# A change to a kernel

A Trainium2 kernel in raw Bass. Each change is traced through the code before it is run; then its result is given, and at the end why.

## The inputs

From the reference program:

~~~python
D_MODEL = 1024
BATCH = 1
SEQ = 128
DEPTH = 2
DEC_BATCH = 1
DEC_SEQ = 256
PAST_LEN = 128
F32 = jnp.float32
NEG = -1e30
GRID_W = 64
HEAD_DIM = 64
SCALE = HEAD_DIM ** -0.5
ROPE_BASE = 10000.0
EPS = 1e-6
HG_HEADS = 4
HG_DK = 64
HG_DV = 64
HG_W = HG_HEADS * HG_DK
HG_CHUNK = 16
WIN_HEADS = 6
WIN_KV = 2
WIN = 128
POOL_GROUPS = 4
POOL_GC = 64
POOL_W = POOL_GROUPS * POOL_GC
POOL_SIZES = (2, 4, 8, 16)
NA_HEADS = 4
NA_KH = 8
NA_KW = 16
NA_QW = 16
NA_SPAN = NA_QW + NA_KW
QBLK = 128
N_BRANCH = 4
BRANCH_W = (HG_W, WIN_HEADS * HEAD_DIM, POOL_W, NA_HEADS * HEAD_DIM)
MIX_W = sum(BRANCH_W)
IN_SIZES = (HG_W, HG_W, HG_W, HG_W, HG_W,
            WIN_HEADS * HEAD_DIM, WIN_KV * HEAD_DIM, WIN_KV * HEAD_DIM,
            POOL_W,
            NA_HEADS * HEAD_DIM, NA_HEADS * HEAD_DIM, NA_HEADS * HEAD_DIM)
IN_COLS = sum(IN_SIZES)
N_EXPERTS = 32
TOP_K = 4
D_EXPERT = 256
D_SHARED = 256
ROUTED_SCALE = 2.5
MOE_BLK = 128
~~~

The reference program's inputs, by name, type and shape:

~~~text
x_prompt: float32 [1, 128, 1024]
x_sample: float32 [1, 256, 1024]
cache_win_k: float32 [1, 2, 128, 2, 64]
cache_win_v: float32 [1, 2, 128, 2, 64]
cache_na_k: float32 [1, 2, 128, 4, 64]
cache_na_v: float32 [1, 2, 128, 4, 64]
state_hgrn: float32 [1, 2, 2, 4, 64, 64]
c: float32 [1, 1024]
c_ctx: float32 [1024]
w_mod: float32 [2, 1024, 6144]
b_mod: float32 [2, 6144]
norm1_g: float32 [2, 1024]
norm2_g: float32 [2, 1024]
w_in: float32 [2, 1024, 2944]
w_mgate: float32 [2, 1024, 4096]
b_mgate: float32 [2, 4096]
hg_lb: float32 [2, 2, 256]
hg_onorm: float32 [2, 64]
win_qn: float32 [2, 64]
win_kn: float32 [2, 64]
win_sink: float32 [2, 6]
pool_w: float32 [2, 4, 64, 64]
pool_scale: float32 [2, 256]
na_qn: float32 [2, 64]
na_kn: float32 [2, 64]
na_rpb: float32 [2, 4, 15, 31]
w_branch: float32 [2, 1152, 1024]
w_out: float32 [2, 1024, 1024]
w_router: float32 [2, 1024, 32]
b_router: float32 [2, 32]
w_eg: float32 [2, 32, 1024, 256]
w_eu: float32 [2, 32, 1024, 256]
w_ed: float32 [2, 32, 256, 1024]
w_sg: float32 [2, 1024, 256]
w_su: float32 [2, 1024, 256]
w_sd: float32 [2, 256, 1024]
~~~

## The kernel

This version passes the check below. Parts that the changes do not touch are left out, as marked.

~~~python
import concourse.bass as bass
from concourse import mybir
from contextlib import ExitStack
F32 = mybir.dt.float32
ALU = mybir.AluOpType
ACT = mybir.ActivationFunctionType
AX = mybir.AxisListType
P = 128
D = 1024
KC = D // P
T = 384
NT = T // P
DEPTH = 2
HD = 64
SCALE = HD ** -0.5
EPS = 1e-6
NEG = -1e30
CH = 16
TC = P // CH
NCH = T // CH
NH = 10
NE = 32
DE = 256
TOPK = 4
ROUTED_SCALE = 2.5
SLOT = KC * 512
NSLOT = 4
NBANK = 4
PADU = 416
UPOS = (8, 152, 280)
NATW = 1664
SROW = 26
SM = {}
# ... lines 34 to 38 left out
SMW = _at
CN = {}
_at = 0
for _n, _w in (("ident", 128), ("onesD", 128), ("blk64", 128), ("mask0", 128), ("mask1", 128), ("chunk", TC),
               ("first", 2 * T), ("nmask", HD), ("wmask", 2 * T), ("cos", 2 * HD), ("sin", 2 * HD),
               ("inv", 2 * PADU), ("eps", 1)):
    CN[_n] = (_at, _at + _w)
    _at += _w
CNW = _at
class Cursor:
    def __init__(self, n):
        self.n, self.at = n, 0
    def next(self):
        i = self.at
        self.at = (i + 1) % self.n
        return i
    def restart(self):
        self.at = 0
def head_place(i):
    if i < 6:
        g = i // 3
        return i % 3, 3, 0, 64 * g, 768 + 64 * g, 64 * g, 2 + i // 2, 64 * (i % 2)
    h = i - 6
    return 4 + h // 2, 6 + h // 2, 1 + h // 2, 64 * (h % 2), 1408 + 64 * h, 128 + 64 * h, 7 + h // 2, 64 * (h % 2)
BRANCH_CHUNKS = ((0, 1), (2, 3, 4), (5, 6), (7, 8))
PROJ = [[(1, 0, 128), (1, 128, 128), (1, 256, 128), (1, 384, 128)],
# ... lines 65 to 69 left out
def nat_col(c):
    if c < 1024:
        return c - 768
    return c - 1280 + 256 if c < 1920 else c - 2176 + 896
def build(nc, A, O):
    ctx = ExitStack()
    with ctx:
        def sb(name, shape):
            return ctx.enter_context(nc.sbuf_tensor(name, shape, F32))
        def sem(name):
            return ctx.enter_context(nc.semaphore(name))
        slots = [sb(f"slot{i}", [P, SLOT]) for i in range(NSLOT)]
        xT = sb("xT", [P, KC, T])
        hT = sb("hT", [P, KC, T])
        nat = sb("nat", [P, NT, NATW])
        qT = sb("qT", [P, 2, T])
        sig = [sb("sigF", [P, 2, T]), sb("sigB", [P, 2, T])]
# ... lines 87 to 98 left out
        scT = sb("scT", [P, KC, 2])
        mT = sb("mT", [P, 6, KC, 2])
        modA = sb("modA", [P, 2, KC, 2])
        rstd = sb("rstd", [P, T])
        lb = sb("lb", [P, DEPTH, 4])
        lbw = sb("lbw", [P, 8, 4])
        lbl = sb("lbl", [P, 2, 4])
        small = sb("small", [P, 64])
        sbig = sb("softmax_small", [P, 64])
        sc = sb("sc", [P, NT, NE])
        sbr = sb("sbr", [P, NT, NE + TOPK])
        rep = sb("rep", [P, NT, NE + TOPK])
        top8 = sb("top8", [P, NT, 8])
        gate = sb("gate", [P, NT, NE])
        arena = sb("arena", [P, 11600])
        used = [0]
        def new_phase():
            used[0] = 0
        def ar(*shape):
            n = 1
            for s in shape:
                n *= s
            a = arena[:, used[0]:used[0] + n]
            used[0] += n
            assert used[0] <= 11600, used[0]
            if len(shape) == 2:
                return a.rearrange("p (a b) -> p a b", b=shape[1])
            if len(shape) == 3:
                return a.rearrange("p (a b c) -> p a b c", b=shape[1], c=shape[2])
            return a
        QE, KE, QX, L, C, DD = (ar(2, T) for _ in range(6))
        S = ar(2, SROW, HD)
        kdN = ar(NT, 256)
        VX = ar(4, TC * HD)
# ... lines 133 to 152 left out
        si = [ar(DE), ar(DE)]
        aa = [ar(DE), ar(DE)]
        aT = [ar(2, P), ar(2, P)]
        acc = nat[:, :, 0:D]
        vb = [ctx.enter_context(nc.psum_tensor(f"vb{i}", [P, 512], F32)) for i in range(NBANK)]
        ab = [ctx.enter_context(nc.psum_tensor(f"ab{i}", [P, 512], F32)) for i in range(NBANK)]
        def c_(name):
            return con[:, CN[name][0]:CN[name][1]]
        def s_(name):
            return sm[:, SM[name][0]:SM[name][1]]
        ident = c_("ident")
        vfull = [sem(f"vfull{i}") for i in range(NBANK)]
        vfree = [sem(f"vfree{i}") for i in range(NBANK)]
# ... lines 166 to 213 left out
        hid_full = [sem("hid_full0"), sem("hid_full1")]
        si_ready = sem("si_ready")
        a_ready = sem("a_ready")
        at_ready = sem("at_ready")
        acc_ready = sem("acc_ready")
        y_ready = sem("y_ready")
        y_stored = sem("y_stored")
        block = ctx.enter_context(nc.Block())
        @block.sync
        def _(sp):
            sp.dma_start(con[:, :], A["con"]).then_inc(start_in, 16)
            sp.dma_start(cT[:, :, :], A["cT"]).then_inc(c_loaded, 16)
            sp.dma_start(xT[:, :, :], A["xT"]).then_inc(start_in, 16)
            cur = Cursor(NSLOT)
            def load(parts):
                s = cur.next()
                sp.wait_ge(freed[s], 1).then_inc(freed[s], -1)
                for dst, src in parts(slots[s]):
                    sp.dma_start(dst, src).then_inc(loaded[s], 32 // len(parts(slots[s])))
            with sp.Fori(0, DEPTH) as l:
                cur.restart()
                def layer(name):
                    return A[name][bass.ds(l, 1)].rearrange("l a b -> (l a) b")
                for b in range(12):
                    load(lambda s: [(s[:, :].rearrange("p (c n) -> p c n", c=KC),
                                     layer("w_mod").rearrange("(p c) n -> p c n", c=KC)[:, :, 512 * b:512 * b + 512])])
                    if b == NSLOT - 1:
                        sp.wait_ge(layer_done, 1).then_inc(layer_done, -1)
                        for dst, name in ((sm[:, :], "sm"), (kcT[:, :, :].rearrange("p a b -> p (a b)"), "kcT"),
                                          (vc[:, :], "vc"), (s0[:, :, :].rearrange("p a b -> p (a b)"), "s0"),
                                          (poolw[:, :, :].rearrange("p a b -> p (a b)"), "poolw")):
                            sp.dma_start(dst, A[name][bass.ds(l, 1)].rearrange("l p n -> (l p) n"))\
                                .then_inc(params_in, 16)
                        sp.dma_start(wr[:, :, :], A["w_router"][bass.ds(l, 1)].rearrange("l (p c) n -> (l p) c n", c=KC))\
                            .then_inc(params_in, 16)
                for b in range(6):
                    w = min(512, 2944 - 512 * b)
                    load(lambda s: [(s[:, 0:KC * w].rearrange("p (c n) -> p c n", c=KC),
                                     layer("w_in").rearrange("(p c) n -> p c n", c=KC)[:, :, 512 * b:512 * b + w])])
                for nb in range(4):
                    load(lambda s: [(s[:, 0:9 * 256].rearrange("p (c n) -> p c n", c=9),
                                     layer("w_branch").rearrange("(c p) n -> p c n", c=9)[:, :, 256 * nb:256 * nb + 256])])
                    for half in range(2):
                        load(lambda s: [(s[:, 2048 * k:2048 * (k + 1)].rearrange("p (c n) -> p c n", c=KC),
                                         layer("w_mgate").rearrange("(p c) n -> p c n", c=KC)[
                                             :, :, D * (2 * half + k) + 256 * nb:D * (2 * half + k) + 256 * nb + 256])
                                        for k in range(2)])
                for half in range(2):
                    load(lambda s: [(s[:, :].rearrange("p (c n) -> p c n", c=4),
                                     layer("w_out")[512 * half:512 * half + 512, :].rearrange("(c p) n -> p c n", c=4))])
                load(lambda s: [(s[:, :].rearrange("p (c n) -> p c n", c=KC)[:, :, DE * k:DE * k + DE],
                                 layer(w).rearrange("(p c) n -> p c n", c=KC)) for k, w in enumerate(("w_sg", "w_su"))])
                load(lambda s: [(s[:, 0:2048].rearrange("p (c n) -> p c n", c=2),
                                 layer("w_sd").rearrange("(c p) n -> p c n", c=2))])
                with sp.Fori(0, NE // 2) as j:
                    for k in range(2):
                        def expert(name):
                            return A[name][bass.ds(l * NE + 2 * j + k, 1)].rearrange("l a b -> (l a) b")
                        load(lambda s: [(s[:, :].rearrange("p (c n) -> p c n", c=KC)[:, :, DE * i:DE * i + DE],
                                         expert(w).rearrange("(p c) n -> p c n", c=KC))
                                        for i, w in enumerate(("w_eg", "w_eu"))])
                        load(lambda s: [(s[:, 0:2048].rearrange("p (c n) -> p c n", c=2),
                                         expert("w_ed").rearrange("(c p) n -> p c n", c=2))])
            sp.wait_ge(y_ready, 1).then_inc(y_ready, -1)
            sp.dma_start(O["yT"], xT[:, :, :]).then_inc(y_stored, 16)
            sp.wait_ge(y_stored, 16)
        @block.tensor
        def _(pe):
            v, a, sl = Cursor(NBANK), Cursor(NBANK), Cursor(NSLOT)
            release = []
            def mm(out, lhsT, rhs, start, stop):
                i = nc.tensor.matmul(out, lhsT, rhs, start=start, stop=stop, skip_group_check=True)
                if release:
                    i.then_inc(freed[release.pop(0)], 1)
                return i
            def group(ring, body):
                b = ring.next()
                banks, full, free = (vb, vfull, vfree) if ring is v else (ab, afull, afree)
                pe.wait_ge(free[b], 1).then_inc(free[b], -1)
                last = body(banks[b])
                last.then_inc(full[b], 1)
            def slot():
                s = sl.next()
                pe.wait_ge(loaded[s], 32).then_inc(loaded[s], -32)
                return s, slots[s]
            def flush():
                while release:
                    pe.drain().then_inc(freed[release.pop(0)], 1)
            def run(out, pairs):
                for k, (x, y) in enumerate(pairs):
                    last = mm(out, x, y, k == 0, k == len(pairs) - 1)
                return last
            def trans(bank, blocks):
                for k, x in enumerate(blocks):
                    last = nc.tensor.transpose(bank[:, P * k:P * k + P], x, ident)
                return last
            def norm():
                pe.wait_ge(sq_ready, 1).then_inc(sq_ready, -1)
                group(a, lambda o: run(o[:, 0:T], [(c_("onesD"), sq[:, c, :]) for c in range(KC)]))
                pe.wait_ge(h_ready, 1).then_inc(h_ready, -1)
            def wview(w, c=KC):
                return w[:, 0:c * (SLOT // c)].rearrange("p (c n) -> p c n", c=c)
            def job_g(k, w, t):
                b = k % 2
                pe.wait_ge(vfree[b], 1).then_inc(vfree[b], -1)
                run(vb[b][:, :], [(hT[:, c, P * t:P * t + P], wview(w)[:, c, :]) for c in range(KC)])\
                    .then_inc(hid_full[b], 1)
            def job_d(j, w):
                pe.wait_ge(a_ready, 1).then_inc(a_ready, -1)
                group(a, lambda o: trans(o, [aa[j % 2][:, P * f:P * f + P] for f in range(2)]))
                pe.wait_ge(at_ready, 1).then_inc(at_ready, -1)
                wd = w[:, 0:2048].rearrange("p (c n) -> p c n", c=2)
                for n in range(2):
                    pe.wait_ge(vfree[2 + n], 1).then_inc(vfree[2 + n], -1)
                    run(vb[2 + n][:, :], [(aT[j % 2][:, f, :], wd[:, f, 512 * n:512 * n + 512]) for f in range(2)])\
                        .then_inc(vfull[2 + n], 1)
            def experts(n):
                pend = None
                k = 0
                for _ in range(n):
                    sg, wg = slot()
                    sd = None
                    for t in range(NT):
                        job_g(k, wg, t)
                        if t == NT - 1:
                            release.append(sg)
                        if pend is not None:
                            job_d(*pend[:2])
                            if pend[2] is not None:
                                release.append(pend[2])
                        if sd is None:
                            sd, wdn = slot()
                        pend = (k, wdn, sd if t == NT - 1 else None)
                        k += 1
                job_d(*pend[:2])
                release.append(pend[2])
                flush()
            for s in range(NSLOT):
                pe.sem_inc(freed[s], 1)
            pe.wait_ge(silu_c_ready, 1).then_inc(silu_c_ready, -1)
            with pe.Fori(0, DEPTH):
                v.restart(), a.restart(), sl.restart()
# ... lines 356 to 390 left out
                            def ds(o):
                                for h2 in range(2):
                                    h = 2 * pr + h2
                                    last = mm(o[64 * h2:64 * h2 + 64, :], kdN[:, t, 64 * h:64 * h + 64], VX[:, h, :],
                                              True, True)
                                return last
# ... lines 397 to 442 left out
                        def s(o):
                            mm(o[:, 0:256], qkT[q, qc, P * t:P * t + P], qkT[q, kc, P:T], True, True)
                            return mm(o[:, 256:T], qkT[q, qc, P * t:P * t + P], kcT[q, cc, :], True, True)
# ... lines 446 to 491 left out
                def router(o):
                    for t in range(NT):
                        last = run(o[:, NE * t:NE * t + NE], [(hT[:, c, P * t:P * t + P], wr[:, c, :]) for c in range(KC)])
                    return last
                group(a, router)
                v.restart(), a.restart()
                experts(1)
                with pe.Fori(0, NE // 2):
                    v.restart(), a.restart()
                    experts(2)
                pe.wait_ge(acc_ready, 1).then_inc(acc_ready, -1)
                v.restart()
                for c in range(KC):
                    group(v, lambda o: trans(o, [acc[:, t, c:D:KC] for t in range(NT)]))
        @block.scalar
        def _(act):
            a = Cursor(NBANK)
            f = nc.scalar.activation
            def empty(body):
                b = a.next()
                act.wait_ge(afull[b], 1).then_inc(afull[b], -1)
                body(ab[b]).then_inc(afree[b], 1)
            def tell(s):
                act.drain().then_inc(s, 1)
            for b in range(NBANK):
                act.sem_inc(afree[b], 1)
            act.wait_ge(c_loaded, 16).then_inc(c_loaded, -16)
            f(scT[:, :, :], cT[:, :, :], ACT.Silu).then_inc(silu_c_ready, 1)
            with act.Fori(0, DEPTH) as l:
                a.restart()
                act.wait_ge(f_ready, 1).then_inc(f_ready, -1)
                f(lbw[:, 1:3, :], lbw[:, 1:3, :], ACT.Exp).then_inc(logf_ready, 1)
                def square():
                    act.wait_ge(x_ready, 1).then_inc(x_ready, -1)
                    f(sq[:, :, :], xT[:, :, :], ACT.Square).then_inc(sq_ready, 1)
                    empty(lambda o: f(rstd[:, :], o[:, 0:T], ACT.Sqrt, bias=c_("eps")))
                    tell(root_ready)
# ... lines 529 to 598 left out
                for nb in range(4):
                    for b in range(4):
                        for n in range(2):
                            act.wait_ge(gb_free, 1).then_inc(gb_free, -1)
                            col = b * KC + 2 * nb + n
                            empty(lambda o: f(gb[k % 2], o[:, 0:T], ACT.Sigmoid, bias=s_("bmg")[:, col:col + 1]))
                            tell(gb_ready)
                            k += 1
                square()
                empty(lambda o: f(sc[:, :, :], o[:, 0:NT * NE].rearrange("p (a b) -> p a b", b=NE), ACT.Sigmoid))
                tell(sc_ready)
                a.restart()
                def silus(j):
                    act.wait_ge(hid_full[j % 2], 1).then_inc(hid_full[j % 2], -1)
                    f(si[j % 2], vb[j % 2][:, 0:DE], ACT.Silu).then_inc(si_ready, 1)
                def transposed(j):
                    empty(lambda o: f(aT[j % 2], o[:, 0:DE].rearrange("p (a b) -> p a b", b=P), ACT.Copy))
                    tell(at_ready)
                def experts(n):
                    for j in range(NT * n + 1):
                        if j < NT * n:
                            silus(j)
                        if j > 0:
                            transposed(j - 1)
                experts(1)
                with act.Fori(0, NE // 2):
                    a.restart()
                    experts(2)
        @block.vector
        def _(dve):
            v = Cursor(NBANK)
            vec = nc.vector
            def settle():
                dve.drain()
            def tell(s):
                dve.drain().then_inc(s, 1)
            def empty(body):
                b = v.next()
                dve.wait_ge(vfull[b], 1).then_inc(vfull[b], -1)
                body(vb[b]).then_inc(vfree[b], 1)
# ... lines 639 to 643 left out
                dve.sem_inc(gb_free, 1)
            vec.memset(uT[:, :, :], 0.0)
            vec.memset(sbr[:, :, :], NEG)
            dve.wait_ge(start_in, 32).then_inc(start_in, -32)
            tell(x_ready)
            with dve.Fori(0, DEPTH) as l:
                v.restart()
                dve.wait_ge(params_in, 96).then_inc(params_in, -96)
# ... lines 652 to 696 left out
                    def padded(o):
                        vec.tensor_copy(uT[:, k, 8:8 + P], o[:, 0:P])
                        return vec.tensor_copy(uT[:, k, 152:152 + 256], o[:, P:T])
# ... lines 700 to 711 left out
                    vec.tensor_tensor_scan(flat(C), c_("first"), flat(L), 0.0, ALU.mult, ALU.add)
# ... lines 713 to 809 left out
                for c0, kb, qn, kn, nq in ((256, 640, "wqn", "wkn", 6), (896, 1152, "nqn", "nkn", 4)):
                    X = nat[:, :, c0:c0 + 512]
# ... lines 812 to 831 left out
                for t in range(NT):
                    X = nat[:, t, 256:768]
                    if t > 0:
                        R = tmp[:, 0:512]
# ... lines 836 to 847 left out
                        X = R
# ... lines 849 to 909 left out
                def residual(s):
                    for c in range(KC):
                        def add(o):
                            vec.scalar_tensor_tensor(xT[:, c, 0:P], o[:, 0:P], mT[:, s, c, 0:1], xT[:, c, 0:P],
                                                     ALU.mult, ALU.add)
                            return vec.scalar_tensor_tensor(xT[:, c, P:T], o[:, P:T], mT[:, s, c, 1:2], xT[:, c, P:T],
                                                            ALU.mult, ALU.add)
                        empty(add)
                    tell(x_ready)
# ... lines 919 to 928 left out
                for t in range(NT):
                    vec.match_replace(rep[:, t, :], top8[:, t, :], sbr[:, t, :], -3e38)
                settle()
                vec.scalar_tensor_tensor(gate[:, :, :], rep[:, :, 0:NE], -2e30, sc[:, :, :], ALU.is_lt, ALU.mult)
                settle()
                vec.reduce_sum(small[:, 48:51], gate[:, :, :], axis=AX.X)
                settle()
                vec.reciprocal(small[:, 52:55], small[:, 48:51])
                settle()
                for t in range(NT):
                    vec.tensor_scalar(gate[:, t, :], gate[:, t, :], small[:, 52 + t:53 + t], ROUTED_SCALE, ALU.mult, ALU.mult)
                settle()
                dve.wait_ge(kv_stored, 64).then_inc(kv_stored, -64)
                def weighted(j, g):
                    dve.wait_ge(si_ready, 1).then_inc(si_ready, -1)
                    vec.scalar_tensor_tensor(aa[j % 2], vb[j % 2][:, DE:2 * DE], g, si[j % 2], ALU.mult, ALU.mult)\
                        .then_inc(vfree[j % 2], 1)
                    tell(a_ready)
                def summed(t, first):
                    for n in range(2):
                        dst = acc[:, t, 512 * n:512 * n + 512]
                        dve.wait_ge(vfull[2 + n], 1).then_inc(vfull[2 + n], -1)
                        if first:
                            i = vec.tensor_copy(dst, vb[2 + n][:, :])
                        else:
                            i = vec.tensor_tensor(dst, vb[2 + n][:, :], dst, ALU.add)
                        i.then_inc(vfree[2 + n], 1)
                def experts(n, gate_of, first):
                    for j in range(NT * n + 1):
                        if j < NT * n:
                            weighted(j, gate_of(j // NT, j % NT))
                        if j > 0:
                            summed((j - 1) % NT, first)
                    settle()
                experts(1, lambda e, t: 1.0, True)
                with dve.Fori(0, NE // 2) as j:
                    v.restart()
                    experts(2, lambda e, t: gate[:, t, bass.ds(2 * j + e, 1)], False)
                v.restart()
                tell(acc_ready)
                residual(5)
                tell(layer_done)
            tell(y_ready)
            dve.wait_ge(fin_stored, 16).then_inc(fin_stored, -16)
_OUTS = [("yT", (P, KC, T)), ("wk", (DEPTH, P, 128)), ("wv", (DEPTH, P, 128)), ("nk", (DEPTH, P, 256)),
         ("nv", (DEPTH, P, 256)), ("fin", (DEPTH, P, 256))]
def constants():
    import numpy as np
    con = np.zeros((P, CNW), np.float32)
    def put(name, x):
        con[:, CN[name][0]:CN[name][1]] = np.asarray(x, np.float32).reshape(P, -1)
# ... lines 980 to 997 left out
    inv = (10000.0 ** (-np.arange(16) / 16)).astype(np.float32)
    cos = np.zeros((256, 4, 16), np.float32)
    sin = np.zeros((256, 4, 16), np.float32)
    for half, pos in enumerate((t // 64, t % 64)):
# ... lines 1002 to 1006 left out
    cnt = np.zeros((4, PADU), np.float32)
# ... lines 1008 to 1013 left out
        both[64 * (g % 2):64 * (g % 2) + 64, g // 2] = cnt[g]
    put("inv", both)
    put("eps", np.full((P, 1), EPS))
    return con
def kernel(**inputs):
    import numpy as np
    import concourse.bacc as bacc
    from concourse.bass_utils import run_bass_kernel_spmd as run
    a = {k: np.asarray(v) for k, v in inputs.items()}
    L_ = DEPTH
    def pc(x):
        return x.reshape(x.shape[:-1] + (P, KC))
    def cp(x):
        return np.swapaxes(x.reshape(x.shape[:-1] + (-1, P)), -1, -2)
    def rows(x):
        return np.broadcast_to(x[:, None, :], (L_, P, x.shape[-1]))
    x = np.concatenate([a["x_prompt"][0], a["x_sample"][0]], axis=0)
    h = {"con": constants(),
         "xT": np.transpose(pc(x), (1, 2, 0)),
         "cT": np.stack([pc(a["c_ctx"]), pc(a["c"][0])], axis=-1)}
    wm = a["w_mod"].reshape(L_, D, 6, P, KC)
    h["w_mod"] = np.swapaxes(wm, -1, -2).reshape(L_, D, 6 * D)
    bm = a["b_mod"].reshape(L_, 6, P, KC).transpose(0, 2, 1, 3)
    sink = np.concatenate([a["win_sink"], np.full((L_, 4), NEG, np.float32)], axis=1)
    h["sm"] = np.concatenate([
        pc(a["norm1_g"]), pc(a["norm2_g"]),
        np.repeat(bm.reshape(L_, P, 48), 2, axis=-1),
        cp(a["b_mgate"]),
        np.tile(a["hg_onorm"], (1, 2))[:, :, None],
        cp(a["pool_scale"]),
        rows(a["b_router"]), rows(a["win_qn"]), rows(a["win_kn"]), rows(a["na_qn"]), rows(a["na_kn"]), rows(sink),
        np.broadcast_to(cp(a["hg_lb"]).transpose(2, 0, 1, 3).reshape(1, P, 8), (L_, P, 8)),
    ], axis=2)
    kw = a["cache_win_k"][0].transpose(0, 2, 3, 1).reshape(L_, P, P)
    kn = a["cache_na_k"][0].transpose(0, 2, 3, 1).reshape(L_, 2, P, P).transpose(0, 2, 1, 3).reshape(L_, P, 256)
    h["kcT"] = np.concatenate([kw, kn], axis=2)
    h["vc"] = np.concatenate([a["cache_win_v"][0].reshape(L_, P, P), a["cache_na_v"][0].reshape(L_, P, 256)], axis=2)
    h["s0"] = a["state_hgrn"][0].reshape(L_, 2, 2, 2, HD, HD).transpose(0, 3, 4, 1, 2, 5).reshape(L_, P, 256)
    h["poolw"] = a["pool_w"].reshape(L_, 2, 2, HD, HD).transpose(0, 2, 3, 1, 4).reshape(L_, P, P)
    h["rpb"] = a["na_rpb"][:, :, ::-1, ::-1].reshape(L_, 4, 465)
    for k in ("w_in", "w_mgate", "w_branch", "w_out", "w_router", "w_sg", "w_su", "w_sd"):
        h[k] = a[k]
    for k in ("w_eg", "w_eu", "w_ed"):
        h[k] = a[k].reshape((L_ * NE,) + a[k].shape[2:])
    nc = bacc.Bacc("TRN2", target_bir_lowering=False, num_devices=1)
    arrays, A, O = {}, {}, {}
    for k, arr in h.items():
        arr = np.ascontiguousarray(arr)
        arrays["in_" + k] = arr
        A[k] = nc.dram_tensor("in_" + k, arr.shape, mybir.dt.from_np(arr.dtype), kind="ExternalInput").ap()
    for k, shape in _OUTS:
        O[k] = nc.dram_tensor("out_" + k, shape, F32, kind="ExternalOutput").ap()
    build(nc, A, O)
    r = run(nc, [arrays], core_ids=[0]).results[0]
    o = {k: r["out_" + k] for k, _ in _OUTS}
    y = np.transpose(o["yT"], (2, 0, 1)).reshape(T, D)
    fin = o["fin"].reshape(L_, 2, HD, 2, 2, HD).transpose(0, 3, 4, 1, 2, 5).reshape(1, L_, 2, 4, HD, HD)
    return (y[None, 0:P], y[None, P:T],
            o["wk"].reshape(1, L_, P, 2, HD), o["wv"].reshape(1, L_, P, 2, HD),
            o["nk"].reshape(1, L_, P, 4, HD), o["nv"].reshape(1, L_, P, 4, HD), fin)
~~~

## The check

Each version is built for the chip and then run in the instruction-level simulator with its race detector on. The run must end, and the outputs must be finite and agree with the reference within bounds. A version can fail by a data race, a semaphore race, a deadlock, NaN or inf, wrong values, a read of memory that it has not written, or a refusal by the build. The simulator fills memory that was never written with NaN and refuses most reads of bytes that still belong to an earlier tile. The race detector takes semaphore waits and drains, with what follows from them, as order. Queue order serves between TensorE's matmuls and transposes, except in the row-tile case below; on another engine it does not order a compute instruction's write after an earlier compute instruction's read, whatever the distance. It also counts as data races, when nothing orders them, two engines on one PSUM bank and 32-partition quadrant, reads included; two matmuls from different row tiles of one tiling mode into one bank and quadrant; and two Pool instructions in which different Q7 cores both read or both write the same 16 partitions, the cores being counted from each operand's start partition. A wait on an engine's compute instruction covers its earlier compute instructions. Most reads of SBUF or PSUM bytes last written under another tensor's name are refused, padding included.

## Change 1, to the kernel above

~~~diff
--- before.py
+++ after.py
@@ -25,6 +25,10 @@
 ROUTED_SCALE = 2.5
 SLOT = KC * 512
 NSLOT = 4
+NJ = 48
+FAR = 1 << 20
+U32 = mybir.dt.uint32
+I32 = mybir.dt.int32
 NBANK = 4
 PADU = 416
 UPOS = (8, 152, 280)
@@ -41,7 +45,8 @@
 _at = 0
 for _n, _w in (("ident", 128), ("onesD", 128), ("blk64", 128), ("mask0", 128), ("mask1", 128), ("chunk", TC),
                ("first", 2 * T), ("nmask", HD), ("wmask", 2 * T), ("cos", 2 * HD), ("sin", 2 * HD),
-               ("inv", 2 * PADU), ("eps", 1)):
+               ("inv", 2 * PADU), ("eps", 1),
+               ("before", P), ("ones", P), ("jobs", NJ), ("token", NT)):
     CN[_n] = (_at, _at + _w)
     _at += _w
 CNW = _at
@@ -99,18 +104,43 @@
         scT = sb("scT", [P, KC, 2])
         mT = sb("mT", [P, 6, KC, 2])
         modA = sb("modA", [P, 2, KC, 2])
-        rstd = sb("rstd", [P, T])
+        rstd = sig[1][:, 0, :]
         lb = sb("lb", [P, DEPTH, 4])
         lbw = sb("lbw", [P, 8, 4])
         lbl = sb("lbl", [P, 2, 4])
         small = sb("small", [P, 64])
         sbig = sb("softmax_small", [P, 64])
-        sc = sb("sc", [P, NT, NE])
+        lease = [0]
+        def moe(*shape):
+            n = shape[0] * (shape[1] if len(shape) > 1 else 1)
+            x = sig[0][:, :, :].rearrange("p a b -> p (a b)")[:, lease[0]:lease[0] + n]
+            lease[0] += n
+            assert lease[0] <= 2 * T
+            return x if len(shape) == 1 else x.rearrange("p (a b) -> p a b", b=shape[1])
+        sc = moe(NT, NE)
         sbr = sb("sbr", [P, NT, NE + TOPK])
-        rep = sb("rep", [P, NT, NE + TOPK])
-        top8 = sb("top8", [P, NT, 8])
-        gate = sb("gate", [P, NT, NE])
-        arena = sb("arena", [P, 11600])
+        rep = moe(NT, NE + TOPK)
+        top8 = moe(NT, 8)
+        gate = moe(NT, NE)
+        def ib(name, shape, dt):
+            return ctx.enter_context(nc.sbuf_tensor(name, shape, dt))
+        chosen = moe(NT, NE)
+        place = moe(NT, NE)
+        nblk = moe(NE)
+        incl = moe(NE)
+        first_job = moe(NE)
+        top_place = moe(NT, 8)
+        place_u = ib("place_u", [P, NT * TOPK], U32)
+        entry = ib("entry", [P, NT, TOPK, 2], F32)
+        empty_table = ib("empty_table", [P, NJ, 2], F32)
+        table = ib("table", [P, NJ, 2], F32)
+        job_expert = ib("job_expert", [1, NJ], I32)
+        job_count = ib("job_count", [1, 2], I32)
+        picked = [ib(f"picked{i}", [P, 2], F32) for i in range(2)]
+        table_d = nc.dram_tensor("job_table", [P * NJ, 2], F32, kind="Internal").ap()
+        h2_d = nc.dram_tensor("h2_rows", [T, D], F32, kind="Internal").ap()
+        sum_d = nc.dram_tensor("expert_sums", [T, D], F32, kind="Internal").ap()
+        arena = sb("arena", [P, 11520])
         used = [0]
         def new_phase():
             used[0] = 0
@@ -120,7 +150,7 @@
                 n *= s
             a = arena[:, used[0]:used[0] + n]
             used[0] += n
-            assert used[0] <= 11600, used[0]
+            assert used[0] <= 11520, used[0]
             if len(shape) == 2:
                 return a.rearrange("p (a b) -> p a b", b=shape[1])
             if len(shape) == 3:
@@ -153,6 +183,12 @@
         si = [ar(DE), ar(DE)]
         aa = [ar(DE), ar(DE)]
         aT = [ar(2, P), ar(2, P)]
+        hN = ar(NT, D)
+        XG = [ar(D), ar(D)]
+        XT = [ar(KC, P), ar(KC, P)]
+        Y = [ar(D), ar(D)]
+        cmp = arena[0:1, 8704:8704 + NJ * NE].rearrange("p (a b) -> p a b", b=NE)
+        eq = ar(NT * TOPK * NE)
         acc = nat[:, :, 0:D]
         vb = [ctx.enter_context(nc.psum_tensor(f"vb{i}", [P, 512], F32)) for i in range(NBANK)]
         ab = [ctx.enter_context(nc.psum_tensor(f"ab{i}", [P, 512], F32)) for i in range(NBANK)]
@@ -216,9 +252,31 @@
         a_ready = sem("a_ready")
         at_ready = sem("at_ready")
         acc_ready = sem("acc_ready")
+        chosen_ready = sem("chosen_ready")
+        hn_ready = sem("h2_rows_evacuated")
+        h2_stored = sem("h2_stored")
+        table_cleared = sem("table_cleared")
+        entries_ready = sem("entries_ready")
+        entries_out = sem("entries_out")
+        table_in = sem("table_in")
+        jobs_sp, jobs_pool, jobs_pe, jobs_act = (sem(f"job_list_ready_{e}") for e in ("sp", "pool", "pe", "act"))
+        shared_ready = sem("shared_ready")
+        shared_stored = sem("shared_stored")
+        rows_out = sem("rows_gathered")
+        sums_out = sem("sums_added")
+        xg_ready = sem("xg_ready")
+        picked_ready = sem("picked_ready")
+        xg_free = sem("xg_free")
+        xt_ready = sem("xt_ready")
+        yj_ready = sem("job_output_ready")
+        yj_free = sem("job_output_free")
+        routed_done = sem("routed_done")
+        acc_in = sem("acc_in")
         y_ready = sem("y_ready")
         y_stored = sem("y_stored")
         block = ctx.enter_context(nc.Block())
+        def job_pairs(eng):
+            return eng.value_load(job_count[0:1, 0:1], min_val=1, max_val=NJ // 2 - 1)
         @block.sync
         def _(sp):
             sp.dma_start(con[:, :], A["con"]).then_inc(start_in, 16)
@@ -265,10 +323,12 @@
                                  layer(w).rearrange("(p c) n -> p c n", c=KC)) for k, w in enumerate(("w_sg", "w_su"))])
                 load(lambda s: [(s[:, 0:2048].rearrange("p (c n) -> p c n", c=2),
                                  layer("w_sd").rearrange("(c p) n -> p c n", c=2))])
-                with sp.Fori(0, NE // 2) as j:
+                sp.wait_ge(jobs_sp, 1).then_inc(jobs_sp, -1)
+                with sp.Fori(0, job_pairs(sp)) as j:
                     for k in range(2):
+                        e = sp.value_load(job_expert[0:1, bass.ds(2 * j + k, 1)], min_val=0, max_val=NE - 1)
                         def expert(name):
-                            return A[name][bass.ds(l * NE + 2 * j + k, 1)].rearrange("l a b -> (l a) b")
+                            return A[name][bass.ds(l * NE + e, 1)].rearrange("l a b -> (l a) b")
                         load(lambda s: [(s[:, :].rearrange("p (c n) -> p c n", c=KC)[:, :, DE * i:DE * i + DE],
                                          expert(w).rearrange("(p c) n -> p c n", c=KC))
                                         for i, w in enumerate(("w_eg", "w_eu"))])
@@ -277,6 +337,44 @@
             sp.wait_ge(y_ready, 1).then_inc(y_ready, -1)
             sp.dma_start(O["yT"], xT[:, :, :]).then_inc(y_stored, 16)
             sp.wait_ge(y_stored, 16)
+        @block.gpsimd
+        def _(pool):
+            def gather(j, b):
+                pool.wait_ge(xg_free, 1).then_inc(xg_free, -1)
+                nc.gpsimd.tensor_copy(picked[b][:, :], table[:, bass.ds(j, 1), :].rearrange("p a b -> p (a b)"))
+                pool.drain().then_inc(picked_ready, 1)
+                pool.indirect_dma_start(XG[b], None, h2_d, bass.IndirectOffsetOnAxis(ap=picked[b][:, 0:1].bitcast(U32), axis=0),
+                                        bounds_check=T - 1, oob_is_err=False).then_inc(rows_out, 16)
+                pool.drain().then_inc(xg_ready, 1)
+            def add(b):
+                pool.wait_ge(yj_ready, 1).then_inc(yj_ready, -1)
+                pool.indirect_dma_start(sum_d, bass.IndirectOffsetOnAxis(ap=picked[b][:, 0:1].bitcast(U32), axis=0), Y[b], None,
+                                        bounds_check=T - 1, oob_is_err=False, compute_op=ALU.add).then_inc(sums_out, 16)
+                pool.drain().then_inc(yj_free, 1)
+            with pool.Fori(0, DEPTH):
+                pool.wait_ge(table_cleared, 16).then_inc(table_cleared, -16)
+                pool.wait_ge(entries_ready, 1).then_inc(entries_ready, -1)
+                for t in range(NT):
+                    for k in range(TOPK):
+                        pool.indirect_dma_start(table_d, bass.IndirectOffsetOnAxis(
+                            ap=place_u[:, TOPK * t + k:TOPK * t + k + 1], axis=0), entry[:, t, k, :], None)\
+                            .then_inc(entries_out, 16)
+                pool.drain()
+                pool.dma_start(table[:, :, :], table_d.rearrange("(p j) w -> p j w", j=NJ)).then_inc(table_in, 16)
+                pool.drain()
+                pool.wait_ge(h2_stored, 16).then_inc(h2_stored, -16)
+                for b in range(2):
+                    nc.gpsimd.memset(XG[b], 0.0)
+                pool.drain()
+                pool.wait_ge(jobs_pool, 1).then_inc(jobs_pool, -1)
+                gather(0, 0)
+                pool.wait_ge(shared_stored, 16).then_inc(shared_stored, -16)
+                with pool.Fori(0, job_pairs(pool)) as j:
+                    gather(2 * j + 1, 1)
+                    add(0)
+                    gather(2 * j + 2, 0)
+                    add(1)
+                pool.drain().then_inc(routed_done, 1)
         @block.tensor
         def _(pe):
             v, a, sl = Cursor(NBANK), Cursor(NBANK), Cursor(NSLOT)
@@ -313,41 +411,23 @@
                 pe.wait_ge(h_ready, 1).then_inc(h_ready, -1)
             def wview(w, c=KC):
                 return w[:, 0:c * (SLOT // c)].rearrange("p (c n) -> p c n", c=c)
-            def job_g(k, w, t):
-                b = k % 2
+            def up(b, x, w):
                 pe.wait_ge(vfree[b], 1).then_inc(vfree[b], -1)
-                run(vb[b][:, :], [(hT[:, c, P * t:P * t + P], wview(w)[:, c, :]) for c in range(KC)])\
-                    .then_inc(hid_full[b], 1)
-            def job_d(j, w):
+                run(vb[b][:, :], [(x(c), wview(w)[:, c, :]) for c in range(KC)]).then_inc(hid_full[b], 1)
+            def hidden(b):
                 pe.wait_ge(a_ready, 1).then_inc(a_ready, -1)
-                group(a, lambda o: trans(o, [aa[j % 2][:, P * f:P * f + P] for f in range(2)]))
+                group(a, lambda o: trans(o, [aa[b][:, P * f:P * f + P] for f in range(2)]))
+            def down(b, w):
                 pe.wait_ge(at_ready, 1).then_inc(at_ready, -1)
                 wd = w[:, 0:2048].rearrange("p (c n) -> p c n", c=2)
                 for n in range(2):
                     pe.wait_ge(vfree[2 + n], 1).then_inc(vfree[2 + n], -1)
-                    run(vb[2 + n][:, :], [(aT[j % 2][:, f, :], wd[:, f, 512 * n:512 * n + 512]) for f in range(2)])\
+                    run(vb[2 + n][:, :], [(aT[b][:, f, :], wd[:, f, 512 * n:512 * n + 512]) for f in range(2)])\
                         .then_inc(vfull[2 + n], 1)
-            def experts(n):
-                pend = None
-                k = 0
-                for _ in range(n):
-                    sg, wg = slot()
-                    sd = None
-                    for t in range(NT):
-                        job_g(k, wg, t)
-                        if t == NT - 1:
-                            release.append(sg)
-                        if pend is not None:
-                            job_d(*pend[:2])
-                            if pend[2] is not None:
-                                release.append(pend[2])
-                        if sd is None:
-                            sd, wdn = slot()
-                        pend = (k, wdn, sd if t == NT - 1 else None)
-                        k += 1
-                job_d(*pend[:2])
-                release.append(pend[2])
-                flush()
+            def turned(b):
+                pe.wait_ge(xg_ready, 1).then_inc(xg_ready, -1)
+                for g in range(2):
+                    group(a, lambda o: trans(o, [XG[b][:, P * c:P * c + P] for c in range(4 * g, 4 * g + 4)]))
             for s in range(NSLOT):
                 pe.sem_inc(freed[s], 1)
             pe.wait_ge(silu_c_ready, 1).then_inc(silu_c_ready, -1)
@@ -494,12 +574,55 @@
                         last = run(o[:, NE * t:NE * t + NE], [(hT[:, c, P * t:P * t + P], wr[:, c, :]) for c in range(KC)])
                     return last
                 group(a, router)
+                pe.wait_ge(chosen_ready, 1).then_inc(chosen_ready, -1)
+                def places(o):
+                    for t in range(NT):
+                        run(o[:, NE * t:NE * t + NE],
+                            [(c_("ones"), chosen[:, u, :]) for u in range(t)] + [(c_("before"), chosen[:, t, :])])
+                    return run(o[:, NE * NT:NE * NT + NE], [(c_("ones"), chosen[:, u, :]) for u in range(NT)])
+                group(v, places)
+                for t in range(NT):
+                    for g in range(2):
+                        group(a, lambda o: trans(o, [hT[:, c, P * t:P * t + P] for c in range(4 * g, 4 * g + 4)]))
                 v.restart(), a.restart()
-                experts(1)
-                with pe.Fori(0, NE // 2):
-                    v.restart(), a.restart()
-                    experts(2)
-                pe.wait_ge(acc_ready, 1).then_inc(acc_ready, -1)
+                (sg, wg), (sd, wd_) = slot(), slot()
+                up(0, lambda c: hT[:, c, 0:P], wg)
+                for t in range(1, NT):
+                    up(t % 2, lambda c: hT[:, c, P * t:P * t + P], wg)
+                    if t == NT - 1:
+                        release.append(sg)
+                    hidden((t - 1) % 2)
+                    down((t - 1) % 2, wd_)
+                hidden((NT - 1) % 2)
+                down((NT - 1) % 2, wd_)
+                release.append(sd)
+                flush()
+                pe.wait_ge(jobs_pe, 1).then_inc(jobs_pe, -1)
+                a.restart()
+                turned(0)
+                with pe.Fori(0, job_pairs(pe)):
+                    a.restart()
+                    pe.wait_ge(xt_ready, 1).then_inc(xt_ready, -1)
+                    sg0, w = slot()
+                    up(0, lambda c: XT[0][:, c, :], w)
+                    release.append(sg0)
+                    turned(1)
+                    hidden(0)
+                    sd0, wd0 = slot()
+                    pe.wait_ge(xt_ready, 1).then_inc(xt_ready, -1)
+                    sg1, w = slot()
+                    up(1, lambda c: XT[1][:, c, :], w)
+                    release.append(sg1)
+                    down(0, wd0)
+                    release.append(sd0)
+                    turned(0)
+                    hidden(1)
+                    sd1, wd1 = slot()
+                    down(1, wd1)
+                    release.append(sd1)
+                    flush()
+                pe.wait_ge(xt_ready, 1).then_inc(xt_ready, -1)
+                pe.wait_ge(acc_in, 16).then_inc(acc_in, -16)
                 v.restart()
                 for c in range(KC):
                     group(v, lambda o: trans(o, [acc[:, t, c:D:KC] for t in range(NT)]))
@@ -520,6 +643,8 @@
             with act.Fori(0, DEPTH) as l:
                 a.restart()
                 act.wait_ge(f_ready, 1).then_inc(f_ready, -1)
+                act.dma_start(table_d.rearrange("(p j) w -> p (j w)", j=NJ), empty_table[:, :, :].rearrange("p a b -> p (a b)"))\
+                    .then_inc(table_cleared, 16)
                 f(lbw[:, 1:3, :], lbw[:, 1:3, :], ACT.Exp).then_inc(logf_ready, 1)
                 def square():
                     act.wait_ge(x_ready, 1).then_inc(x_ready, -1)
@@ -607,23 +732,43 @@
                 square()
                 empty(lambda o: f(sc[:, :, :], o[:, 0:NT * NE].rearrange("p (a b) -> p a b", b=NE), ACT.Sigmoid))
                 tell(sc_ready)
+                for t in range(NT):
+                    for g in range(2):
+                        empty(lambda o: f(hN[:, t, 512 * g:512 * g + 512], o[:, :], ACT.Copy))
+                act.drain()
+                act.dma_start(h2_d.rearrange("(t p) n -> p t n", p=P), hN[:, :, :]).then_inc(h2_stored, 16)
                 a.restart()
-                def silus(j):
-                    act.wait_ge(hid_full[j % 2], 1).then_inc(hid_full[j % 2], -1)
-                    f(si[j % 2], vb[j % 2][:, 0:DE], ACT.Silu).then_inc(si_ready, 1)
-                def transposed(j):
-                    empty(lambda o: f(aT[j % 2], o[:, 0:DE].rearrange("p (a b) -> p a b", b=P), ACT.Copy))
+                def silus(b):
+                    act.wait_ge(hid_full[b], 1).then_inc(hid_full[b], -1)
+                    f(si[b], vb[b][:, 0:DE], ACT.Silu).then_inc(si_ready, 1)
+                def transposed(b):
+                    empty(lambda o: f(aT[b], o[:, 0:DE].rearrange("p (a b) -> p a b", b=P), ACT.Copy))
                     tell(at_ready)
-                def experts(n):
-                    for j in range(NT * n + 1):
-                        if j < NT * n:
-                            silus(j)
-                        if j > 0:
-                            transposed(j - 1)
-                experts(1)
-                with act.Fori(0, NE // 2):
+                def turned(b):
+                    for g in range(2):
+                        empty(lambda o: f(XT[b][:, 4 * g:4 * g + 4, :], o[:, :].rearrange("p (a b) -> p a b", b=P), ACT.Copy))
+                    act.drain().then_inc(xt_ready, 1)
+                    tell(xg_free)
+                silus(0)
+                for t in range(1, NT):
+                    silus(t % 2)
+                    transposed((t - 1) % 2)
+                transposed((NT - 1) % 2)
+                act.wait_ge(shared_ready, 1).then_inc(shared_ready, -1)
+                act.dma_start(sum_d.rearrange("(t p) n -> p t n", p=P), acc).then_inc(shared_stored, 16)
+                act.wait_ge(jobs_act, 1).then_inc(jobs_act, -1)
+                a.restart()
+                turned(0)
+                with act.Fori(0, job_pairs(act)):
                     a.restart()
-                    experts(2)
+                    silus(0)
+                    turned(1)
+                    transposed(0)
+                    silus(1)
+                    turned(0)
+                    transposed(1)
+                act.wait_ge(routed_done, 1).then_inc(routed_done, -1)
+                act.dma_start(acc, sum_d.rearrange("(t p) n -> p t n", p=P)).then_inc(acc_in, 16)
         @block.vector
         def _(dve):
             v = Cursor(NBANK)
@@ -644,7 +789,14 @@
                 dve.sem_inc(gb_free, 1)
             vec.memset(uT[:, :, :], 0.0)
             vec.memset(sbr[:, :, :], NEG)
+            vec.memset(empty_table[:, :, 0].bitcast(I32), FAR)
+            vec.memset(empty_table[:, :, 1], 0.0)
+            for b in range(2):
+                dve.sem_inc(xg_free, 1)
+                dve.sem_inc(yj_free, 1)
             dve.wait_ge(start_in, 32).then_inc(start_in, -32)
+            for t in range(NT):
+                vec.tensor_copy(entry[:, t, :, 0].bitcast(U32), c_("token")[:, t:t + 1].to_broadcast([P, TOPK]))
             tell(x_ready)
             with dve.Fori(0, DEPTH) as l:
                 v.restart()
@@ -929,6 +1081,8 @@
                 for t in range(NT):
                     vec.match_replace(rep[:, t, :], top8[:, t, :], sbr[:, t, :], -3e38)
                 settle()
+                vec.tensor_scalar(chosen[:, :, :], rep[:, :, 0:NE], -2e30, None, ALU.is_lt)
+                tell(chosen_ready)
                 vec.scalar_tensor_tensor(gate[:, :, :], rep[:, :, 0:NE], -2e30, sc[:, :, :], ALU.is_lt, ALU.mult)
                 settle()
                 vec.reduce_sum(small[:, 48:51], gate[:, :, :], axis=AX.X)
@@ -937,35 +1091,87 @@
                 settle()
                 for t in range(NT):
                     vec.tensor_scalar(gate[:, t, :], gate[:, t, :], small[:, 52 + t:53 + t], ROUTED_SCALE, ALU.mult, ALU.mult)
-                settle()
+                b = v.next()
+                dve.wait_ge(vfull[b], 1).then_inc(vfull[b], -1)
+                cnt = vb[b][:, NT * NE:NT * NE + NE]
+                pos = vb[b][:, 0:NT * NE].rearrange("p (a b) -> p a b", b=NE)
+                vec.tensor_scalar(nblk[:, :], cnt, 1.0, None, ALU.is_ge)
+                vec.tensor_scalar(place[:, :, :], pos, float(P), 1.0 - P * NJ, ALU.is_ge, ALU.mult)
+                vec.tensor_scalar(rep[:, :, 0:NE], pos, 2.0 * P, 1.0 - P * NJ, ALU.is_ge, ALU.mult)
+                settle()
+                for k in (1, 2):
+                    vec.scalar_tensor_tensor(nblk[:, :], cnt, k * P + 1.0, nblk[:, :], ALU.is_ge, ALU.add)
+                    settle()
+                vec.tensor_tensor_scan(incl[:, :], c_("ones")[:, 0:NE], nblk[:, :], 0.0, ALU.mult, ALU.add)
+                vec.tensor_tensor(place[:, :, :], place[:, :, :], rep[:, :, 0:NE], ALU.add)
+                settle()
+                vec.scalar_tensor_tensor(place[:, :, :], pos, float(NJ), place[:, :, :], ALU.mult, ALU.add)
+                vec.scalar_tensor_tensor(first_job[:, :], incl[:, :], 1.0, nblk[:, :], ALU.add, ALU.subtract)
+                settle()
+                dve.sem_inc(vfree[b], 1)
+                vec.tensor_tensor(place[:, :, :], place[:, :, :], first_job[:, :].unsqueeze(1).to_broadcast([P, NT, NE]),
+                                  ALU.add)
+                settle()
+                vec.tensor_tensor(place[:, :, :], place[:, :, :], chosen[:, :, :], ALU.mult)
+                settle()
+                for t in range(NT):
+                    vec.max(top_place[:, t, :], place[:, t, :])
+                settle()
+                vec.tensor_scalar(place_u[:, :].rearrange("p (a b) -> p a b", b=TOPK), top_place[:, :, 0:TOPK], -1.0, None,
+                                  ALU.add)
+                for t in range(NT):
+                    e3 = eq[:, TOPK * NE * t:TOPK * NE * (t + 1)].rearrange("p (a b) -> p a b", b=NE)
+                    vec.tensor_tensor(e3, place[:, t, :].unsqueeze(1).to_broadcast([P, TOPK, NE]),
+                                      top_place[:, t, 0:TOPK].unsqueeze(2).to_broadcast([P, TOPK, NE]), ALU.is_equal)
+                settle()
+                for t in range(NT):
+                    e3 = eq[:, TOPK * NE * t:TOPK * NE * (t + 1)].rearrange("p (a b) -> p a b", b=NE)
+                    vec.tensor_tensor(e3, e3, gate[:, t, :].unsqueeze(1).to_broadcast([P, TOPK, NE]), ALU.mult)
+                settle()
+                vec.reduce_sum(entry[:, :, :, 1], eq.rearrange("p (t a b) -> p t a b", a=TOPK, b=NE), axis=AX.X)
+                tell(entries_ready)
+                vec.tensor_tensor(cmp, incl[0:1, :].unsqueeze(1).to_broadcast([1, NJ, NE]),
+                                  c_("jobs")[0:1, :].unsqueeze(2).to_broadcast([1, NJ, NE]), ALU.is_le)
+                settle()
+                vec.reduce_sum(small[0:1, 0:NJ], cmp, axis=AX.X)
+                settle()
+                vec.tensor_scalar(job_expert[:, :], small[0:1, 0:NJ], NE - 1.0, None, ALU.min)
+                vec.tensor_scalar(sbig[0:1, 0:NJ // 2], c_("jobs")[0:1, 0:NJ:2], incl[0:1, NE - 1:NE], None, ALU.is_lt)
+                settle()
+                vec.reduce_sum(sbig[0:1, 60:61], sbig[0:1, 0:NJ // 2], axis=AX.X)
+                settle()
+                vec.tensor_copy(job_count[:, 0:1], sbig[0:1, 60:61])
+                tell(jobs_sp)
+                tell(jobs_pool)
+                tell(jobs_pe)
+                tell(jobs_act)
                 dve.wait_ge(kv_stored, 64).then_inc(kv_stored, -64)
-                def weighted(j, g):
+                def weighted(b, g):
                     dve.wait_ge(si_ready, 1).then_inc(si_ready, -1)
-                    vec.scalar_tensor_tensor(aa[j % 2], vb[j % 2][:, DE:2 * DE], g, si[j % 2], ALU.mult, ALU.mult)\
-                        .then_inc(vfree[j % 2], 1)
+                    vec.scalar_tensor_tensor(aa[b], vb[b][:, DE:2 * DE], g, si[b], ALU.mult, ALU.mult)\
+                        .then_inc(vfree[b], 1)
                     tell(a_ready)
-                def summed(t, first):
+                def out_rows(dst):
                     for n in range(2):
-                        dst = acc[:, t, 512 * n:512 * n + 512]
                         dve.wait_ge(vfull[2 + n], 1).then_inc(vfull[2 + n], -1)
-                        if first:
-                            i = vec.tensor_copy(dst, vb[2 + n][:, :])
-                        else:
-                            i = vec.tensor_tensor(dst, vb[2 + n][:, :], dst, ALU.add)
-                        i.then_inc(vfree[2 + n], 1)
-                def experts(n, gate_of, first):
-                    for j in range(NT * n + 1):
-                        if j < NT * n:
-                            weighted(j, gate_of(j // NT, j % NT))
-                        if j > 0:
-                            summed((j - 1) % NT, first)
-                    settle()
-                experts(1, lambda e, t: 1.0, True)
-                with dve.Fori(0, NE // 2) as j:
-                    v.restart()
-                    experts(2, lambda e, t: gate[:, t, bass.ds(2 * j + e, 1)], False)
+                        vec.tensor_copy(dst[:, 512 * n:512 * n + 512], vb[2 + n][:, :]).then_inc(vfree[2 + n], 1)
+                weighted(0, 1.0)
+                for t in range(1, NT):
+                    weighted(t % 2, 1.0)
+                    out_rows(acc[:, t - 1, :])
+                out_rows(acc[:, NT - 1, :])
+                tell(shared_ready)
+                with dve.Fori(0, job_pairs(dve)):
+                    dve.wait_ge(picked_ready, 1).then_inc(picked_ready, -1)
+                    weighted(0, picked[0][:, 1:2])
+                    dve.wait_ge(picked_ready, 1).then_inc(picked_ready, -1)
+                    weighted(1, picked[1][:, 1:2])
+                    for b in range(2):
+                        dve.wait_ge(yj_free, 1).then_inc(yj_free, -1)
+                        out_rows(Y[b])
+                        tell(yj_ready)
+                dve.wait_ge(picked_ready, 1).then_inc(picked_ready, -1)
                 v.restart()
-                tell(acc_ready)
                 residual(5)
                 tell(layer_done)
             tell(y_ready)
@@ -1014,6 +1220,10 @@
         both[64 * (g % 2):64 * (g % 2) + 64, g // 2] = cnt[g]
     put("inv", both)
     put("eps", np.full((P, 1), EPS))
+    put("before", i[:, None] < i[None])
+    put("ones", np.ones((P, P)))
+    put("jobs", np.broadcast_to(np.arange(NJ), (P, NJ)))
+    put("token", i[:, None] + P * np.arange(NT)[None])
     return con
 def kernel(**inputs):
     import numpy as np
~~~

### Trace

1. Hunks in order.
- Constants: NJ=48, FAR=1<<20, U32/I32. `con` gains before, ones, jobs, token (128+128+48+3 columns).
- `rstd` becomes a view of `sig[1]`. sc, rep, top8, gate and the new chosen, place, nblk, incl, first_job, top_place become views of `sig[0]`.
- New SBUF: place_u, entry, empty_table, table, job_expert, job_count, picked. New DRAM: table_d, h2_d, sum_d. Arena is 11520; it gains hN, XG, XT, Y, cmp, eq.
- About 20 new semaphores.
- SP: expert index by `value_load`, trip count from job_count.
- New Pool block: scatter, table load, gathers, accumulating adds.
- PE, ACT and DVE: row transposes, the job list and the loop over job pairs.
- Host: the four new constants.

2. Space. Removed per partition: 384+96+108+24+96+80 = 788 words. Added: 307+12+24+96+96+50+4 = 589. The total shrinks.
The `moe` lease: 96+108+24+96+96+96+32+32+32+24 = 636, and 636 <= 768 satisfies its assertion.

3. Do the aliases collide? `rstd` lies in `sig[1]`, and the router views lie in `sig[0]`, under the tensors' own names, so no foreign name is read. The router views are written after the second norm, when the branch results have already gone through the residual. Some uses of sig sit in left-out lines (norm, scores), so nothing is claimed about those. The printed lines give no collision.

4. Is the list arithmetic right? For pos=130, `place` is 130*48 + (1-6144) + first_job, which is 97 + first_job. After the -1 that is row 2*48 + first_job: partition 2 of the expert's second job. first_job is `incl + 1 - nblk`, positive for a chosen expert, so the four largest places are the chosen ones. Counts reach at most 384, so two threshold terms suffice.
Blocks: 1536 assignments over 32 experts stay below 46, so pairs <= 23. The last gather index 2j+2 is at most 46, inside the 48.

5. Slots. Loads per layer before the loop: 12+6+12+2+2 = 34, phase 2. Each pair makes 4 loads, so PE and SP keep the phase each trip.
Ring `a` in one trip on PE: turned(1) takes 0,1; hidden(0) takes 2; turned(0) takes 3,0; hidden(1) takes 1. ACT empties turned(1) 0,1, transposed(0) 2, turned(0) 3,0, transposed(1) 1. They match.
The `places` bank is taken by `v.next()` on both sides and given back by `dve.sem_inc(vfree[b], 1)` after a settle.

6. Can the loop deadlock? Trip 0: gather(0,0) and gather(1,1) spend the two `xg_free` credits. PE runs up(0), turned(1), hidden(0), up(1), down(0), then turned(0) waits for gather(2,0). Pool reaches that after add(0), which waits `yj_ready`. DVE gives it after weighted(1), fed by silus(1), which ACT runs before turned(0). The chain closes.
Totals for n pairs: xg_free 2n+1 taken and 2n+1 given; picked_ready 2n+1 both sides; xt_ready 2n+1 both sides, with the extra wait after the PE loop. Balanced on the middle and last trips and over both layers.

7. First writes. empty_table and the token column are written by DVE before the loop; `entry[...,1]` before entries_ready. table_d is cleared by a DMA whose `table_cleared` Pool waits for at 16. XG is zeroed before a gather that skips out-of-range rows, so skipped rows are finite. job_count is written before the four `tell`s. The cmp view covers Y bytes on partition 0, and DVE writes Y only later. Nothing is unwritten if the DMAs land in time.

8. Do they land in time? First Pool sequence: twelve scatters `.then_inc(entries_out, 16)`, then `pool.drain()`, then `pool.dma_start(table..., table_d...)`, with `.then_inc(table_in, 16)`, then `pool.drain()`. A search of the printed blocks for `wait_ge(entries_out` or `wait_ge(table_in` finds none; both names occur only at declaration and in `then_inc`.
The question is whether a drain stands for the landed bytes. The Trainium skill's PSUM page says a drain waits for the engine to go idle. Its DMA page says transfers issued from GpSimd run on the 16 SDMA engines, that two DMAs are not ordered by sharing an engine or queue, and that the author's ordering is the full completion increment. A drain covers Pool's descriptor generation, not the SDMA writes.
So the load of `table` reads table_d rows that the scatters may still be writing, and nothing orders the two.

9. Same question for gathers. In trip 0, `tensor_copy(picked[b], table[...])` reads SBUF that the table load writes, after a drain only. Then the gather into `XG[b]` increments `rows_out`, never waited for, and `pool.drain().then_inc(xg_ready, 1)` releases PE, whose `turned(0)` transposes XG[0]. DMA write against PE read: unordered.

10. The adds. add(0) issues `compute_op=ALU.add` into sum_d, `.then_inc(sums_out, 16)`, never waited for; `yj_free` follows a drain, so on the next trip DVE may overwrite Y[0] while it is still being read.
A token has four experts, so jobs 0 and 1 may both add to its row. The Trainium skill's DMA page warns that an accumulate reads its destination and writes later, and that an access in between is lost without a wait on the semaphore. At the end `routed_done` also follows a drain, and ACT then reads sum_d.

11. By contrast, the ACT-issued transfers are closed: h2_stored, shared_stored, table_cleared and acc_in are each waited for at 16. Only Pool's DMAs lack a consumer.

12. Weighing. The arithmetic, rings, credits and space hold. Four families of Pool DMA (scatter, table load, gather, add) have no completion wait anywhere; the first met is scatter to table_d against the table load, in layer 0, on every schedule. Wrong sums, or reads of `table` before its first write, could follow from the same gap, but the unordered pair comes first. The one doubt is whether the checker's drain on Pool also covers software-generated DMAs, which no page states. Forecast: a data race.

Verdict before the run: it fails with a data race (chance of passing: 22 in 100).

### Result

The version passed the check.

## Why change 1 passed

A near version failed with a data race:

~~~text
RaceCondition: Single-core race (core 0)
WRITE(small) without proper synchronization with prior op READ(small) which is DVE instruction #530, but this WRITE is only synchronized with DVE instructions through #529.
Prior Instruction I-4167 : DVE TensorScalarPtr out=[dt.int32@job_expert_set:[[48, 1], [1, 48]]] in=[dt.float32@small_set:[[64, 1], [1, 48]], 31] op0=AluOpType.min reverse0=False op1=AluOpType.bypass reverse1=False apply_transpose=False is_tensor_scalar_addr=False is_scalar_tensor_tensor=False is_tensor_tensor_scan=False negate_second_output=False 
[cut]
~~~

From that version to this one:

~~~diff
--- before.py
+++ after.py
@@ -733,5 +733,4 @@
                 empty(lambda o: f(sc[:, :, :], o[:, 0:NT * NE].rearrange("p (a b) -> p a b", b=NE), ACT.Sigmoid))
                 tell(sc_ready)
-                a.restart()
                 for t in range(NT):
                     for g in range(2):
@@ -1138,9 +1137,9 @@
                 settle()
                 vec.tensor_scalar(job_expert[:, :], small[0:1, 0:NJ], NE - 1.0, None, ALU.min)
-                vec.tensor_scalar(small[0:1, 0:NJ // 2], c_("jobs")[0:1, 0:NJ:2], incl[0:1, NE - 1:NE], None, ALU.is_lt)
-                settle()
-                vec.reduce_sum(small[0:1, 60:61], small[0:1, 0:NJ // 2], axis=AX.X)
-                settle()
-                vec.tensor_copy(job_count[:, 0:1], small[0:1, 60:61])
+                vec.tensor_scalar(sbig[0:1, 0:NJ // 2], c_("jobs")[0:1, 0:NJ:2], incl[0:1, NE - 1:NE], None, ALU.is_lt)
+                settle()
+                vec.reduce_sum(sbig[0:1, 60:61], sbig[0:1, 0:NJ // 2], axis=AX.X)
+                settle()
+                vec.tensor_copy(job_count[:, 0:1], sbig[0:1, 60:61])
                 tell(jobs_sp)
                 tell(jobs_pool)
~~~

The checker's rule, as the check's text gives it, is that drains count as order and that queue order on DVE does not place a write after an earlier read.

The place where the near version broke is the job list. `job_expert` is computed from `small[0:1, 0:NJ]`, and with no `settle()` between, the next `vec.tensor_scalar` writes its result. Here it writes `sbig[0:1, 0:NJ // 2]`, another buffer, so the unfinished read of `small` meets no write. The near version wrote `small[0:1, 0:NJ // 2]` there, and its message names that pair: a WRITE(small) synchronized only through #529, against the `min` read #530, whose output is `job_expert`.

The missing waits on `entries_out`, `table_in`, `rows_out` and `sums_out` do not fail the check. Each Pool transfer is followed by `pool.drain()` before anything is told or issued that depends on it, and the pass indicates that the checker takes that drain as covering the transfer.

The Trainium skill's DMA page states that the ordering is the full completion increment; whether a Pool drain suffices on a chip is not settled by this run.

The trace in hindsight. Steps 8 to 10 went wrong, and step 12 built its forecast of a data race on them. Step 8 claimed "A drain covers Pool's descriptor generation, not the SDMA writes" and concluded that nothing orders the scatters and the table load. The check's text says the detector takes "semaphore waits and drains, with what follows from them, as order", and every Pool DMA has a `pool.drain()` behind it. The skill page's chip rule was put in the checker's place, and the doubt that step 12 admits should have been weighed first.

No step visited the line after `vec.tensor_scalar(job_expert[:, :], small[0:1, 0:NJ], ...)`. That line follows without a `settle()` and is where the near version raced; `sbig` as its output closes the race.

Step 5 counted ring `a` only inside the loop. It passed over the row transposes, where PE restarts only after them and ACT's `a.restart()` also stands after the `hN` copies. The near version had another restart before those copies; no run shows what that alone does.

To carry over. When a change adds a chain of small DVE instructions, check each write against the reads just before it with no drain between, and note whether the output is another buffer. Judge a Pool DMA ordered by a Pool drain under the check's stated rule separately from the skill page's completion-semaphore rule.
